# A change to a kernel

A Trainium2 kernel in raw Bass. Each change is traced through the code before it is run; then its result is given, and at the end why.

## The inputs

From the reference program:

~~~python
D_MODEL = 1024
BATCH = 1
SEQ = 512
DEPTH = 2
N_A_LAYERS = DEPTH // 2
N_B_LAYERS = DEPTH - N_A_LAYERS
D_FF = 4 * D_MODEL
NORM_EPS = 1e-6
NEG = -1e30
DIFF_HEAD_DIM = 64
DIFF_HEADS = D_MODEL // (2 * DIFF_HEAD_DIM)
Q_BLOCK = 128
REL_BUCKETS = 32
REL_MAX_DIST = 128
REL_HEADS = 2 * DIFF_HEADS
NSA_HEAD_DIM = 64
NSA_HEADS = D_MODEL // NSA_HEAD_DIM
NSA_KV_HEADS = 4
NSA_GROUP = NSA_HEADS // NSA_KV_HEADS
CMP_LEN = 32
CMP_STRIDE = 16
CMP_HIDDEN = 256
SLC_LEN = 64
SLC_TOPK = 16
SLC_FORCED_LOCAL = 2
FORCE_BONUS = 1e4
WINDOW = 512
NSA_Q_BLOCK = 32
NSA_IN_COLS = NSA_HEADS * NSA_HEAD_DIM + 3 * NSA_HEADS
KV_COLS = 6 * NSA_KV_HEADS * NSA_HEAD_DIM
DEPTH_2 = 1
D_MIX = D_MODEL
SSD_WIDTH = D_MIX // 2
SSD_HEAD_DIM = 64
SSD_HEADS = SSD_WIDTH // SSD_HEAD_DIM
SSD_GROUPS = 2
SSD_STATE = 128
SSD_CONV = 4
SSD_CHUNK = 128
ATTN_WIDTH = D_MIX // 4
ATTN_HEAD_DIM = 64
ATTN_HEADS = ATTN_WIDTH // ATTN_HEAD_DIM
ATTN_BLOCK = 128
CONV_KERNEL = 31
N_EXPERT_GROUPS = 4
def setup_inputs(seed=0):
    out = dict(first_inputs(seed))
    for name, value in second_inputs(seed + 1).items():
        if name != "x":
            out[name + "_2"] = value
    return out
def setup_inputs(seed=0):
    import zlib
    import numpy as np
    out = dict(_drawn_inputs(seed))
    spreads = {}
    factors = {'attn_norm': 4.241,
     'a_subln': 5.806,
     'kv_ada_b': 6.801,
     'kv_norm': 8.0,
     'cmp_pos': 4.323,
     'norm_mix_g_2': 5.763,
     'ssd_conv_b_2': 6.833,
     'ssd_d_2': 64.0,
     'ssd_norm_g_2': 8.0,
     'fox_f_bias_2': 48.872,
     'fox_norm_g_2': 8.0,
     'cm_conv_b_2': 8.0,
     'cm_ln_g_2': 8.0,
     'cm_ln_b_2': 8.0,
     'norm_ffn_g_2': 5.463,
     'b_router_group_2': 8.0,
     'b_router_expert_2': 8.0,
     'final_norm_g_2': 8.287}
    for name, (base, spread) in spreads.items():
        noise = np.random.default_rng([zlib.crc32(name.encode()), seed]).standard_normal(out[name].shape)
        drawn = base * np.exp(spread * noise) if base else spread * noise
        out[name] = __import__('jax').numpy.asarray(drawn.astype(out[name].dtype))
    for name, factor in factors.items():
        out[name] = (out[name] * factor).astype(out[name].dtype)
    return out
~~~

## The kernel

This version passes the check below. Parts that the changes do not touch are left out, as marked.

~~~python
import math
from contextlib import ExitStack
import numpy as np
import concourse.bass as bass
from concourse import mybir
F32 = mybir.dt.float32
I32 = mybir.dt.int32
U32 = mybir.dt.uint32
ACT = mybir.ActivationFunctionType
ALU = mybir.AluOpType
AX = mybir.AxisListType
P = 128
# ... lines 13 to 15 left out
KT = D // P
# ... lines 17 to 79 left out
    def __init__(self, eng, sem, base=0):
        self.eng, self.sem, self.base, self.n = eng, sem, base, 0
# ... lines 82 to 94 left out
    def sem(self, name):
        s = self.stack.enter_context(self.nc.semaphore(name))
        self.sems.append(s)
        return s
# ... lines 99 to 140 left out
    return dve.scalar_tensor_tensor(w, w, 1.0, row, ALU.mult, ALU.mult, accum_out=out)
# ... lines 142 to 153 left out
def phase_start(nc, m):
    with Phase(nc) as ph:
        sem = ph.sem
        small, consts, xin, sig, chn, cond_in, cond_ok, mod_done, bias_mm, bias_sb, lamc, sqd, paired, summed, rooted, inverse = (
            sem(s) for s in ("small", "consts", "xin", "sig", "chn", "cond_in", "cond_ok", "mod_done",
                             "bias_mm", "bias_sb", "lamc", "sqd", "paired", "summed", "rooted", "inverse"))
# ... lines 160 to 164 left out
        with nc.Block(no_gpsimd_drain=True) as block:
# ... lines 166 to 177 left out
            def _(act):
                act.wait_ge(small, 16)
                act.activation(sg, m.vec[:, 0:16], ACT.Exp, scale=-1.0).then_inc(sig, 1)
# ... lines 181 to 185 left out
                act.activation(crow.rearrange("p (b n) -> p b n", b=2), m.ps[:, 1:3, :], ACT.Copy).then_inc(cond_ok, 1)
# ... lines 187 to 191 left out
                act.activation(m.st[:, 0:NT], m.ps[:, 3:3 + NT, 0], ACT.Sqrt, bias=m.eps[:, 0:1], scale=1.0 / D
                               ).then_inc(rooted, 1)
            @block.vector
            def _(dve):
# ... lines 196 to 225 left out
                dve.reciprocal(m.st[:, 0:NT], m.st[:, 0:NT]).then_inc(inverse, 1)
# ... lines 227 to 231 left out
            def _(pe):
# ... lines 233 to 251 left out
                pe.wait_ge(inverse, 1)
# ... lines 253 to 273 left out
def square_rows(m, act, sq, scale, j, freed, sqd, tile=None):
# ... lines 275 to 277 left out
    if scale is None:
        act.activation(sq.at(j), m.xT[:, f, :], ACT.Square).then_inc(sqd, 1)
    else:
        act.activation(sq.at(j), m.xT[:, f, :], ACT.Square, scale=scale[:, f:f + 1]).then_inc(sqd, 1)
# ... lines 282 to 300 left out
def scale_rows(m, dve, outs, scaled, tiles=range(KT)):
    for j, (_, out) in enumerate(outs):
        for k in tiles:
            dve.scalar_tensor_tensor(out[:, k, :], m.xT[:, k, :], m.gain[:, 8 * j + k:8 * j + k + 1], m.ps[:, 7, :],
                                     ALU.mult, ALU.mult).then_inc(scaled, 1)
def shift_rows(act, outs, scaled, h_ok):
    for j, (shift, out) in enumerate(outs):
        for k in range(KT):
            act.wait_ge(scaled, KT * j + k + 1)
# ... lines 310 to 321 left out
def phase_diff(nc, m):
# ... lines 323 to 335 left out
    st = take(14592, 64)
# ... lines 337 to 350 left out
    with Phase(nc) as ph:
        sem = ph.sem
# ... lines 353 to 357 left out
        inverse, spread, normed, first_out, first_sb, sums_ok = (sem(x) for x in (
            "inverse", "spread", "normed", "first_out", "first_sb", "sums_ok"))
# ... lines 360 to 363 left out
        with nc.Block(no_gpsimd_drain=True) as block:
# ... lines 365 to 385 left out
            def _(pe):
# ... lines 387 to 399 left out
                def project(h, j, k0, k1):
                    n = weights(h)
                    w = m.ring[:, n % RING, :].rearrange("p (k n) -> p k n", k=8)
                    if k0 == 0:
# ... lines 404 to 406 left out
                        elif j == 2:
# ... lines 408 to 410 left out
                        elif j == 1:
# ... lines 412 to 423 left out
                def scores(h, i):
# ... lines 425 to 428 left out
                    for mm in range(2):
# ... lines 430 to 434 left out
                        elif i < 3:
# ... lines 436 to 441 left out
                def finish(h):
# ... lines 443 to 461 left out
                    for kt in range(NT):
                        if kt == 0:
                            pe.wait_ge(tr_a, 2 * h + 1)
                        elif kt == 1:
                            pe.wait_ge(tr_d, h + 1)
                        elif kt == 2:
# ... lines 468 to 471 left out
                def head_norm(n):
                    pe.wait_ge(inverse, 1)
                    if n == 0:
                        pe.wait_ge(tr_a, 2 * norming - 1)
                    elif n == 1:
# ... lines 477 to 480 left out
                def first_product(p):
# ... lines 482 to 484 left out
                    elif p == 2:
# ... lines 486 to 532 left out
            def _(act):
                def q_evac(h):
                    act.wait_ge(proj, 3 * h + 1)
                    act.activation(blocks(qs[:, h % 2, :]), blocks(m.ps[:, 2, :])[:, :, ::-1], ACT.Copy, scale=SCALE
                                   ).then_inc(q_sb, 1)
                def v_evac(h):
# ... lines 539 to 541 left out
                    act.activation(vs, m.ps[:, 4, :], ACT.Copy).then_inc(v_sb, 1)
                def vt_evac(h):
# ... lines 544 to 546 left out
                    act.activation(vt[:, h % 2, :], m.ps[:, 2, :], ACT.Copy).then_inc(v_tok, 1)
                def exps(h, i):
                    for mm in range(2):
                        act.wait_ge(biased, place(h, i, mm) + 1)
                        e = ex[:, mm, off[i]:off[i] + (i + 1) * P]
                        act.activation(e, e, ACT.Exp, scale=-1.0, bias=mx[:, mm, i:i + 1],
                                       accum_out=sm[:, mm, i:i + 1]).then_inc(expd, 1)
                def first_copy(c):
                    act.wait_ge(first_out, 2 * c + 2)
                    act.activation(begun_p1(m)[:, 512 * c:512 * (c + 1)], m.ps[:, out_bank(2 * c), :], ACT.Copy).then_inc(first_sb, 1)
                def output(h):
                    act.wait_ge(pv, h + 1)
                    act.activation(oT[:, h, :], m.ps[:, 4, :], ACT.Copy).then_inc(o_sb, 1)
# ... lines 560 to 562 left out
                for k in range(KT):
                    if k >= 2:
                        act.wait_ge(first_done, 2 * k - 2)
                    act.activation(m.gain[:, k:k + 1], m.mod0[:, 8 + k:9 + k], ACT.Identity, scale=fl(m, "attn_norm0")[:, k:k + 1],
# ... lines 567 to 572 left out
                    act.activation(m.hT[:, k, :], m.hT[:, k, :], ACT.Identity, scale=m.gain[:, k:k + 1], bias=m.mod0[:, k:k + 1]
# ... lines 574 to 577 left out
                for h in range(heads):
# ... lines 579 to 595 left out
                    for c in (0, 2):
# ... lines 597 to 599 left out
                        act.activation(aT[:, koff[c]:koff[c] + width[c]], m.ps[:, landing[c], 0:width[c]], ACT.Copy
# ... lines 601 to 609 left out
            def _(dve):
# ... lines 611 to 654 left out
                for h in range(heads):
# ... lines 656 to 686 left out
                    if h == rooting:
                        dve.wait_ge(rooted, 1)
                        dve.reciprocal(m.st[:, 0:NT * early], m.st[:, 0:NT * early]).then_inc(inverse, 1)
# ... lines 690 to 725 left out
def phase_residual(nc, m, name, actT, gate, gains, parts=(), silu=()):
# ... lines 727 to 752 left out
    with Phase(nc) as ph:
        sem = ph.sem
# ... lines 755 to 757 left out
        added, sqd, freed, summed, rooted, inverse, chn = (sem(x) for x in ("added", "sqd", "freed", "summed", "rooted", "inverse", "chn"))
# ... lines 759 to 761 left out
        with nc.Block(no_gpsimd_drain=True) as block:
# ... lines 763 to 769 left out
            def _(pe):
# ... lines 771 to 773 left out
                def ready(k):
# ... lines 775 to 778 left out
                def product(name, p, a, b, k0=None):
                    for k in range(4):
                        if k0 is not None:
                            ready(k0 + k)
# ... lines 783 to 840 left out
                pe.wait_ge(inverse, 1)
                spread_rows(m, pe, m.ps[:, 7, :], m.st[:, 0:NT])
            @block.scalar
            def _(act):
# ... lines 845 to 848 left out
                for h in range(0 if begun else 2):
                    act.wait_ge(prod, order_of("P1", 2 * h + 1))
                    act.activation(p1_all[:, 2 * H * h:2 * H * (h + 1)], m.ps[:, 2 * h, :], ACT.Copy).then_inc(p1_ok, 1)
# ... lines 852 to 859 left out
                act.activation(m.st[:, 0:NT], m.ps[:, 0, 0:NT], ACT.Sqrt, bias=m.eps[:, 0:1], scale=1.0 / D).then_inc(rooted, 1)
            @block.vector
            def _(dve):
# ... lines 863 to 879 left out
                def joined(j, f, h, a, b, done):
# ... lines 881 to 885 left out
                for j, (gain, scale) in enumerate(gains):
                    dve.scalar_tensor_tensor(m.gain[:, 8 * j:8 * j + 8], scale, 1.0, gain, ALU.add, ALU.mult)
# ... lines 888 to 902 left out
                for p, (c, q) in enumerate(pairs):
# ... lines 904 to 914 left out
                    joined(4 * p, f, 0, p1, out_of("P2", p), c11_ok)
# ... lines 916 to 920 left out
                    joined(4 * p + 1, g, 1, u3, out_of("P5", p), c22_ok)
                    dve.wait_ge(prod, order_of("P4", p))
                    joined(4 * p + 2, g, 0, u3, out_of("P4", p), c21_ok)
# ... lines 924 to 926 left out
                    joined(4 * p + 3, f, 1, u4, out_of("P3", p), c12_ok)
                    dve.sem_inc(added, 1)
                dve.wait_ge(rooted, 1)
                dve.reciprocal(m.st[:, 0:NT], m.st[:, 0:NT]).then_inc(inverse, 1)
def phase_mlp(nc, m, name1, name2, shift, gate, cvec, mod_out, mod_bias, width, gains, inner=None):
# ... lines 932 to 994 left out
    with Phase(nc) as ph:
        sem = ph.sem
# ... lines 997 to 1002 left out
        added, mod2_done, chn2, sqd, freed, sqd2, freed2, summed, whole, rooted, inverse = (
            sem(s) for s in ("added", "mod2_done", "chn2", "sqd", "freed", "sqd2",
                             "freed2", "summed", "whole", "rooted", "inverse"))
        weighed = sem("weighed")
# ... lines 1007 to 1010 left out
        with nc.Block(no_gpsimd_drain=True) as block:
# ... lines 1012 to 1025 left out
            def _(pe):
# ... lines 1027 to 1122 left out
                for s in range(2, len(steps) - 2):
# ... lines 1124 to 1131 left out
                    if s == 24:
# ... lines 1133 to 1135 left out
                        else:
                            pe.wait_ge(freed2, 3)
                            pe.wait_ge(weighed, 1)
# ... lines 1139 to 1151 left out
                pe.wait_ge(inverse, 1)
                spread_rows(m, pe, m.ps[:, 7, :], m.st[:, 0:NT])
            @block.scalar
            def _(act):
# ... lines 1156 to 1162 left out
                act.activation(crow.rearrange("p (b n) -> p b n", b=2), m.ps[:, 5:7, :], ACT.Copy).then_inc(cond_ok, 1)
                for i, (c, q) in enumerate(pairs):
# ... lines 1165 to 1168 left out
                    act.activation(p1, place(i, "P1"), ACT.Copy).then_inc(p1_ok, 1)
# ... lines 1170 to 1177 left out
                for half in range(2):
# ... lines 1179 to 1181 left out
                    act.activation(v1, m.ps[:, bank["P1"], :], ACT.Copy).then_inc(v1_ok, 1)
# ... lines 1183 to 1189 left out
                if inner is None:
                    act.wait_ge(summed, 4)
                    act.activation(m.st[:, 0:NT], sums_at[:, 0, :], ACT.Sqrt, bias=m.eps[:, 0:1], scale=1.0 / D).then_inc(rooted, 1)
                else:
                    act.wait_ge(whole, 1)
                    act.activation(m.st[:, 0:NT], m.st[:, 0:NT], ACT.Sqrt, bias=m.eps2[:], scale=1.0 / D).then_inc(rooted, 1)
                    act.activation(m.st[:, NT:2 * NT], m.st[:, NT:2 * NT], ACT.Sqrt, bias=m.eps[:, 0:1], scale=1.0 / D
                                   ).then_inc(rooted, 1)
            @block.vector
            def _(dve):
# ... lines 1200 to 1279 left out
                def joined(f, h):
# ... lines 1281 to 1289 left out
                def outputs(half):
# ... lines 1291 to 1304 left out
                    joined(f + 2, 1)
# ... lines 1306 to 1308 left out
                    joined(f, 0)
# ... lines 1310 to 1312 left out
                    joined(f + 2, 0)
# ... lines 1314 to 1317 left out
                    joined(f, 1)
# ... lines 1319 to 1322 left out
                if inner is not None:
# ... lines 1324 to 1328 left out
                    dve.tensor_tensor(factors[:, :, 1], inner, inner, ALU.mult).then_inc(weighed, 1)
# ... lines 1330 to 1344 left out
                for j, (gain, scale) in enumerate(gains):
                    g = m.gain[:, 8 * j:8 * j + 8]
                    ins = dve.scalar_tensor_tensor(g, scale, 1.0, gain, ALU.add, ALU.mult)
# ... lines 1348 to 1356 left out
                dve.reciprocal(m.st[:, 0:NT], m.st[:, 0:NT]).then_inc(inverse, 1)
# ... lines 1358 to 1360 left out
def phase_cmp(nc, m):
# ... lines 1362 to 1368 left out
    with Phase(nc) as ph:
        sem = ph.sem
# ... lines 1371 to 1382 left out
        with nc.Block(no_gpsimd_drain=True) as block:
# ... lines 1384 to 1448 left out
            def _(act):
                shift_rows(act, outs, hs, h_ok)
                copies(act, lambda o, i: act.activation(o, i, ACT.Copy), 1)
                act.wait_ge(gl, 1)
                act.wait_ge(zeroed, 4)
                for half in range(2):
                    rows = slice(64 * half, 64 * half + 48)
                    act.activation(blocks(m.tmp[rows, 0:T]), blocks(m.ps[rows, 4, :])[:, :, ::-1], ACT.Copy).then_inc(logits, 1)
# ... lines 1457 to 1483 left out
def phase_nsa(nc, m):
# ... lines 1485 to 1519 left out
    with Phase(nc) as ph:
        sem = ph.sem
        (proj, q_sb, k_sb, v_sb, score, biased, expd, inv, scaled, tr, tr_a, tr_d, vtr, v_tok, pv, omm, o_sb, cscore,
         cs_in, cmax, cexp, cready, ctr, pct_sb, chn) = (
            sem(s) for s in ("proj", "q_sb", "k_sb", "v_sb", "score", "biased", "expd", "inv", "scaled", "tr", "tr_a",
# ... lines 1525 to 1529 left out
        with nc.Block(no_gpsimd_drain=True) as block:
# ... lines 1531 to 1548 left out
            def _(pe):
                def piece(g, v, k0, k1):
# ... lines 1551 to 1554 left out
                    elif k0 == 0:
# ... lines 1556 to 1558 left out
                        elif v == 0:
                            pe.wait_ge(q_sb, 2 * g)
                            pe.wait_ge(v_tok, g)
                        elif v == 1:
                            pe.wait_ge(q_sb, 2 * g + 1)
                        elif v == 2:
# ... lines 1565 to 1579 left out
                def scores(n, which):
# ... lines 1581 to 1584 left out
                    for i in which:
                        for h in range(2):
                            if i >= 2 and n >= 2:
                                pe.wait_ge(turned_in[h], 3 * (n - 2) + i % 2 + 2)
                            elif i >= 2 and n:
                                pe.wait_ge(biased, place(n - 1, i - 2, h) + 1)
                            elif i < 2:
# ... lines 1592 to 1605 left out
                def transposes(n):
                    e = ex[n % 2]
                    pe.wait_ge(scaled, 8 * n + 8)
# ... lines 1609 to 1650 left out
                def first_product(p):
# ... lines 1652 to 1656 left out
                    elif p == 2:
# ... lines 1658 to 1691 left out
            def _(act):
                def evac(g, v):
# ... lines 1694 to 1696 left out
                    if j < 2:
                        act.activation(blocks(qs[:, g % 2, j, :]), blocks(m.ps[:, spot(g, v), :])[:, :, ::-1], ACT.Copy, scale=SCALE
                                       ).then_inc(q_sb, 1)
                    else:
                        if j == 2 and g:
                            act.wait_ge(vtr, g)
                        act.activation(vT[64 * (j - 2):64 * (j - 2) + 64, :], m.ps[64:128, spot(g, v), :], ACT.Copy).then_inc(v_sb, 1)
                def v_evac(g):
                    act.wait_ge(vtr, g + 1)
                    act.activation(vt[:, g % 2, :, :], m.ps[:, 7, :].rearrange("p (k n) -> p k n", k=NT),
                                   ACT.Copy).then_inc(v_tok, 1)
                def exps(n, which):
                    for i in which:
                        for h in range(2):
                            act.wait_ge(biased, place(n, i, h) + 1)
                            e = ex[n % 2][:, h, off[i]:off[i] + (i + 1) * P]
                            act.activation(e, e, ACT.Exp, scale=-1.0, bias=mx[:, n % 2, h, i:i + 1],
                                           accum_out=sm[:, n % 2, h, i:i + 1]).then_inc(expd, 1)
                def first_copy(c):
                    act.wait_ge(first_out, 2 * c + 2)
                    act.activation(begun_p1(m)[:, 512 * c:512 * (c + 1)], m.ps[:, 7, :], ACT.Copy).then_inc(first_sb, 1)
# ... lines 1718 to 1722 left out
                for n in range(units):
# ... lines 1724 to 1738 left out
                    for c in range(3):
# ... lines 1740 to 1742 left out
                        act.activation(aT[:, 0, koff[c]:koff[c] + width[c]], m.ps[:, landing(c, 0), 0:width[c]],
                                       ACT.Copy).then_inc(tr_a, 1)
                    if v == 1:
# ... lines 1746 to 1748 left out
                        act.activation(pcT, m.ps[:, 4, :], ACT.Copy).then_inc(pct_sb, 1)
                    if n == units - 1:
                        first_copy(1)
                    if v % 2 == 1:
                        p2 = v // 2
                        act.wait_ge(omm, 2 * g + p2 + 1)
                        act.activation(m.oT[:, 2 * g + p2, :], m.ps[:, 6, :], ACT.Copy).then_inc(o_sb, 1)
            @block.vector
            def _(dve):
# ... lines 1758 to 1777 left out
                def scale(n):
# ... lines 1779 to 1786 left out
                    for i in range(NT):
                        for h in range(2):
                            e = ex[n % 2][:, h, off[i]:off[i] + (i + 1) * P]
                            dve.tensor_scalar(e, e, rc[:, n % 2, h, i:i + 1], None, ALU.mult).then_inc(scaled, 1)
# ... lines 1791 to 1814 left out
                for n in range(units):
# ... lines 1816 to 1821 left out
                    scale(n)
# ... lines 1823 to 1848 left out
def phase_mix(nc, m):
# ... lines 1850 to 1900 left out
    with Phase(nc) as ph:
        sem = ph.sem
        (hs, h_ok, x_spread, vrows, dtf_in, vread, tile_in, ev_a, u_in, padded, conv, sig, ready, expd, summed, ac, decayed,
         chn) = (sem(s) for s in (
            "hs", "h_ok", "x_spread", "vrows", "dtf_in", "vread", "tile_in", "ev_a", "u_in", "padded", "conv", "sig", "ready",
            "expd", "summed", "ac", "decayed", "chn"))
        xt, rb, er_ok, msk, dexp, xd, bt, btc, cbt, cpr, mready, yd, st, stn, fin = (sem(s) for s in (
            "xt", "rb", "er_ok", "msk", "dexp", "xd", "bt", "btc", "cbt", "cpr", "mready", "yd", "st", "stn", "fin"))
        nbs, nbc, score, biased, fexp, inv, scaled, tr, tr_a, tr_d, pv, o_sb = (sem(s) for s in (
            "nbs", "nbc", "score", "biased", "fexp", "inv", "scaled", "tr", "tr_a", "tr_d", "pv", "o_sb"))
# ... lines 1911 to 1916 left out
        with nc.Block(no_gpsimd_drain=True) as block:
# ... lines 1918 to 1925 left out
            def _(pe):
                def piece(n, k0, k1):
                    c, j = n // 4 + 1, n % 4
                    chunk, full, val = ring_chunk(m, at + c)
                    if k0 == 0:
# ... lines 1931 to 1934 left out
                        elif n in (5, 7):
                            pe.wait_ge(u_in, n // 2 - 1)
                        elif n in (4, 6):
                            pe.wait_ge(ev_a, n // 2 - 1)
                        elif 8 <= n < 14:
                            pe.wait_ge(ev_a, n - 5)
                        elif 14 <= n < 17:
                            pe.wait_ge(ev_a, n - 3)
                        elif n >= 17:
# ... lines 1944 to 2000 left out
                def scores(n, which):
                    pe.wait_ge(ev_a, 12 + 2 * n)
                    for i in which:
                        for h in range(2):
# ... lines 2005 to 2007 left out
                            elif n == 0 and i == 2:
                                pe.wait_ge(fin, 4)
                            elif i >= 2:
# ... lines 2011 to 2018 left out
                def transposes(n):
                    pe.wait_ge(scaled, 8 * n + 8)
                    for c, kts in enumerate(turned):
                        for h in range(2):
                            if n:
                                pe.wait_ge(turned_in[h], 3 * (n - 1) + c + 1)
                            elif c:
# ... lines 2026 to 2063 left out
                pe.wait_ge(ready, 2)
# ... lines 2065 to 2124 left out
            def _(act):
                def raw_row(j):
                    act.wait_ge(tile_in, 5 + j)
                    act.activation(raw[:, j, 3:515], m.ps[:, tile_bank(4 + j), :], ACT.Copy).then_inc(ev_a, 1)
# ... lines 2129 to 2131 left out
                def query_key(n):
                    act.wait_ge(tile_in, n + 1)
                    out = (kk if n % 2 else q)[:, (n - 12) // 2, :]
                    act.activation(out, m.ps[:, tile_bank(n), :], ACT.Copy, scale=1.0 if n % 2 else SCALE).then_inc(ev_a, 1)
                def decays(n):
# ... lines 2137 to 2147 left out
                    act.activation(btok[:, n % 2, :], m.ps[:, 4, 0:P], ACT.Copy).then_inc(btc, 1)
                def key_row(h, bank):
                    act.wait_ge(nbs, h + 1)
                    act.activation(nb[h], m.ps[:, bank, :], ACT.Copy).then_inc(nbc, 1)
                def z_row(j):
# ... lines 2153 to 2155 left out
                    act.activation(zt[:, j % 2, :], m.ps[:, 0, :], ACT.Tanh, scale=0.5).then_inc(tz, 1)
                def exps(n):
                    for i in rows:
                        for h in range(2):
                            act.wait_ge(biased, place(n, i, h) + 1)
                            row = ex[n][:, h, off[i]:off[i] + (i + 1) * P]
                            act.activation(row, row, ACT.Exp, scale=-1.0, bias=mx[:, n, h, i:i + 1],
                                           accum_out=sm[:, n, h, i:i + 1]).then_inc(fexp, 1)
                def copies(n):
                    for c in range(3):
# ... lines 2166 to 2168 left out
                        act.activation(aT[0][:, koff[c]:koff[c] + width[c]], m.ps[:, landing(c, 0), 0:width[c]],
                                       ACT.Copy).then_inc(tr_a, 1)
# ... lines 2171 to 2177 left out
                act.wait_ge(ready, 1)
# ... lines 2179 to 2181 left out
                act.activation(v[:, :, :], m.ps[:, 2:6, 0:256], ACT.Copy).then_inc(vread, 1)
# ... lines 2183 to 2224 left out
                act.activation(m.oT[:, 4, :], m.ps[:, 1, :], ACT.Copy).then_inc(o_sb, 1)
# ... lines 2226 to 2235 left out
                act.activation(m.oT[:, 5, :], m.ps[:, 1, :], ACT.Copy).then_inc(o_sb, 1)
                act.wait_ge(stat, 1)
                act.activation(m.st[:, 0:16], m.ps[:, 0, 0:16], ACT.Sqrt, bias=m.eps[:, 0:1], scale=1.0 / 256).then_inc(rooted, 1)
            @block.vector
            def _(dve):
# ... lines 2241 to 2307 left out
                def scale(n):
# ... lines 2309 to 2311 left out
                    for i in range(NT):
                        for h in range(2):
                            row = ex[n][:, h, off[i]:off[i] + (i + 1) * P]
                            dve.tensor_scalar(row, row, rc[:, n, h, i:i + 1], None, ALU.mult).then_inc(scaled, 1)
# ... lines 2316 to 2339 left out
                dve.tensor_tensor(e, e, m.dtf, ALU.min).then_inc(ready, 1)
# ... lines 2341 to 2352 left out
                dve.tensor_tensor(da, d[:, :, 0:8], an[:, None, :].to_broadcast([P, NT, 8]), ALU.mult).then_inc(ready, 1)
# ... lines 2354 to 2414 left out
                scale(0)
# ... lines 2416 to 2418 left out
                scale(1)
# ... lines 2420 to 2427 left out
def load_order():
# ... lines 2429 to 2436 left out
    for t in range(BLOCKS):
        if t + 1 < BLOCKS - 1:
            stages += [("g", t + 1), ("u", t + 1)]
        elif t + 1 == BLOCKS:
# ... lines 2441 to 2472 left out
def phase_route(nc, m):
# ... lines 2474 to 2509 left out
    with Phase(nc) as ph:
        sem = ph.sem
# ... lines 2512 to 2521 left out
        with nc.Block(no_gpsimd_drain=True) as block:
# ... lines 2523 to 2591 left out
            def _(act):
                shift_rows(act, outs, hs, h_ok)
                act.wait_ge(gate_in, 1)
                act.activation(gate_rows(m).rearrange("p (b n) -> p b n", b=2), m.ps[:, 4:6, :], ACT.Copy).then_inc(gate_ok, 1)
                act.wait_ge(eg, 1)
                act.activation(ge, ge, ACT.Exp).then_inc(expd, 1)
                for i in range(NT):
                    act.wait_ge(tr, i + 1)
                    act.activation(rows[:, i, :].rearrange("p (b n) -> p b n", b=2), m.ps[:, 4 + 2 * (i % 2):6 + 2 * (i % 2), :],
                                   ACT.Copy).then_inc(ev, 1)
# ... lines 2602 to 2605 left out
                for h in range(2):
                    act.wait_ge(xpick, h + 1)
                    act.activation(xt0[:, 512 * h:512 * h + 512], m.ps[:, 4 + h, :], ACT.Copy).then_inc(xa, 1)
                act.wait_ge(second_turned, 1)
                act.activation(xt1[:, 0:512], m.ps[:, 0, :], ACT.Copy).then_inc(second_kept, 1)
# ... lines 2611 to 2723 left out
                c1.link(dve.tensor_reduce(bex, cmp, AX.X, ALU.add))
                c1.link(dve.tensor_scalar(bex, bex, float(EXPERTS - 1), None, ALU.min))
                c1.link(dve.tensor_copy(m.bexp[:, 0:OVER], bex))
                c1.link(dve.tensor_copy(m.bexp[:, OVER:OVER + 1], incl[:, EXPERTS - 1:EXPERTS]))
                dve.wait_ge(second_turned, 1)
                dve.tensor_copy(xt1[:, 512:1024], m.ps[:, 1, :]).then_inc(second_kept, 1)
            @block.sync
            def _(sp):
                for i in range(HELD_EARLY, WBUF + 1):
                    if LOADS[i][2] >= PINNED:
                        sp.wait_ge(ordered, 1)
                    if i == 7:
                        sp.wait_ge(tr, NT)
                    elif i == 8:
                        sp.wait_ge(xpick, 2)
                        sp.wait_ge(m.written, 16 * NT)
                    elif i == WBUF:
                        sp.wait_ge(gate_used, 1)
                    load_expert(m, sp, i)
            @block.gpsimd
            def _(pool):
                pool.wait_ge(m.written, 16 * NT)
                pool.wait_ge(xpick, 2)
                pool.wait_ge(slotted, 1)
                for t in (1, 2):
                    gather_rows(m, pool, gathered_rows(m)[t % 2], PLACES[t]).then_inc(m.xin[t % 2], 16)
def phase_experts(nc, m):
    b = m.big
    bufs = weight_buffers(m)
    two = lambda o, n: b[:, o:o + 2 * n].rearrange("p (s n) -> p s n", s=2)
    xb = gathered_rows(m)
    xt = expert_rows(m)
    hid = [m.vec[:, D:D + 512], m.rs[:]]
    unused = CON["tri_ones"][0] + D
    ht = [m.zero[:], m.con[:, unused:unused + 512]]
    y = two(12288, 1024)
    ident = con(m, "ident")
    spread = m.tmp[:, 0:T]
    last = BLOCKS - 1
    yrows = [bufs[j].rearrange("p (i n) -> p i n", i=NT) for j in FREE]
    with Phase(nc) as ph:
        sem = ph.sem
        xtr, xa, xd, g_ok, u_ok, sil, hid_ok, htr, ht_ok, da, dn, ya, yb = (sem(x) for x in (
            "xtr", "xa", "xd", "g_ok", "u_ok", "sil", "hid_ok", "htr", "ht_ok", "da", "dn", "ya", "yb"))
        turned, kept, spread_ok, loose, placed, joined = (sem(x) for x in (
            "turned", "kept", "spread_ok", "loose", "placed", "joined"))
        yo = [sem(f"yo{j}") for j in range(2)]
        yin = [sem(f"yin{j}") for j in range(NT)]
        tail = FinalNorm(m, sem)
        def weights(kind, t):
            return [i for i, x in enumerate(LOADS) if x[:2] == (kind, t)]
        with nc.Block(no_gpsimd_drain=True) as block:
            @block.sync
            def _(sp):
                stage = {"g": g_ok, "u": u_ok, "d": dn}
                for i in range(WBUF + 1, len(LOADS)):
                    kind, t, _ = LOADS[HOMES[i][2]]
                    if t or kind == "d":
                        sp.wait_ge(stage[kind], t + 1)
                    load_expert(m, sp, i)
                sp.wait_ge(xtr, last)
                sp.dma_start(final_gain(m), m.d_final).then_inc(m.gain_in, 16)
                sp.wait_ge(dn, last)
                for s in range(2):
                    sp.wait_ge(yo[s], 16 * ((last + 1 - s) // 2))
                for i in range(NT):
                    for j in range(2):
                        sp.dma_start(yrows[j][:, i, :], m.d_yt[j * T + i * P:j * T + (i + 1) * P, :]).then_inc(yin[i], 16)
                tail.store(sp, 0)
            @block.gpsimd
            def _(pool):
                pool.wait_ge(m.zfill, 32)
                for t in range(BLOCKS):
                    if 3 <= t + 2 < BLOCKS:
                        pool.wait_ge(xtr, t + 1)
                        gather_rows(m, pool, xb[t % 2], PLACES[t + 2]).then_inc(m.xin[t % 2], 16)
                    if t < last:
                        pool.wait_ge(ya, t + 1)
                        pool.wait_ge(yb, t + 1)
                        col = BLOCKS + OVER + PLACES[t]
# ... lines 2804 to 2809 stand in the diff
                    own = [(i, HOMES[i]) for i in weights(kind, t)]
                    steps = KT if width == 512 else 4
                    for _, (j, times, _) in own:
                        pe.wait_ge(m.wfull[j], 16 * times)
                    for c, out in enumerate(outs):
                        for k in range(steps):
                            for h, (_, (j, _, _)) in enumerate(own):
                                a, z = (0, P) if len(own) == 1 else (64 * h, 64 * h + 64)
                                ins = pe.matmul(out[a:z, :], left[:, k * P + a:k * P + z],
                                                bufs[j][:, k * width + c * 512:k * width + (c + 1) * 512],
                                                start=(k == 0), stop=(k == steps - 1))
                        if len(outs) == 2 and c == 0:
                            ins.then_inc(da, 1)
                    return ins
                def front(t):
                    s = t % 2
                    if t >= 2:
                        pe.wait_ge(m.xin[s], 16 * ((t + 1) // 2))
                        if t >= 3:
                            pe.wait_ge(kept, min(t - 2, KT))
                        for k in range(KT):
                            ins = pe.transpose(m.ps[:, k // 4, (k % 4) * P:(k % 4 + 1) * P], xb[s][:, k * P:(k + 1) * P], ident)
                        ins.then_inc(xtr, 1)
                    pe.wait_ge(xa, t + 1)
                    pe.wait_ge(xd, t + 1)
                    for j, (kind, done) in enumerate((("g", g_ok), ("u", u_ok))):
                        product(kind, t, [m.ps[:, 2 + 2 * s + j, :]], xt[:, s, :], 512).then_inc(done, 1)
                def down(t):
                    s = t % 2
                    pe.wait_ge(hid_ok, t + 1)
                    for k in range(4):
                        ins = pe.transpose(m.ps[:, 0, k * P:(k + 1) * P], hid[s][:, k * P:(k + 1) * P], ident)
                    ins.then_inc(htr, 1)
                    if 1 <= t <= KT:
                        for i in range(NT):
                            ins = pe.transpose(m.ps[:, 1, i * P:(i + 1) * P], m.xT[:, t - 1, i * P:(i + 1) * P], ident)
                        ins.then_inc(turned, 1)
                    pe.wait_ge(ht_ok, t + 1)
                    if t:
                        pe.wait_ge(ya, t)
                        pe.wait_ge(yb, t)
                    product("d", t, [m.ps[:, 6, :], m.ps[:, 7, :]], ht[s], D).then_inc(dn, 1)
                for done, n in ((xtr, 2), (g_ok, 1), (u_ok, 1)):
                    pe.sem_inc(done, n)
                for t in range(BLOCKS):
                    if 1 <= t + 1 < last:
                        front(t + 1)
                    elif t == last:
                        front(t)
                    down(t)
                pe.wait_ge(spread_ok, 1)
                for i in range(NT):
                    for h, done in enumerate((ya, yb)):
                        pe.wait_ge(done, BLOCKS)
                        by_pe = i == NT - 1
                        if by_pe:
                            pe.wait_ge(yin[i], 32)
                            for j in range(2):
                                pe.matmul(m.ps[:, 2 * i + h, :], ident, yrows[j][:, i, h * 512:(h + 1) * 512], start=(j == 0), stop=False)
                        pe.matmul(m.ps[:, 2 * i + h, :], spread[:, i * P:(i + 1) * P], y[:, last % 2, h * 512:(h + 1) * 512],
                                  start=not by_pe, stop=True).then_inc(loose, 1)
            @block.scalar
            def _(act):
                def x_half(t):
                    act.wait_ge(xtr, t + 1)
                    act.activation(xt[:, t % 2, 0:512], m.ps[:, 0, :], ACT.Copy).then_inc(xa, 1)
                def gate(t):
                    act.wait_ge(g_ok, t + 1)
                    act.activation(hid[t % 2], m.ps[:, 2 + 2 * (t % 2), :], ACT.Silu).then_inc(sil, 1)
                def hid_turned(t):
                    act.wait_ge(htr, t + 1)
                    act.activation(ht[t % 2], m.ps[:, 0, :], ACT.Copy).then_inc(ht_ok, 1)
                act.sem_inc(xa, 2)
                act.wait_ge(m.zfill, 32)
                gate(0)
                for t in range(last - 1):
                    if t:
                        x_half(t + 1)
                    hid_turned(t)
                    gate(t + 1)
                hid_turned(last - 1)
                x_half(last)
                gate(last)
                hid_turned(last)
                tail.root_table(act)
                tail.squares(act, joined, 0)
            @block.vector
            def _(dve):
                c1 = Chain(dve, placed)
                def x_half(t):
                    dve.wait_ge(xtr, t + 1)
                    dve.tensor_copy(xt[:, t % 2, 512:1024], m.ps[:, 1, :]).then_inc(xd, 1)
                def product(t):
                    s = t % 2
                    dve.wait_ge(u_ok, t + 1)
                    dve.wait_ge(sil, t + 1)
                    dve.tensor_tensor(hid[s], hid[s], m.ps[:, 3 + 2 * s, :], ALU.mult).then_inc(hid_ok, 1)
                def tile_turned(t):
                    if 1 <= t <= KT:
                        dve.wait_ge(turned, t)
                        dve.tensor_copy(m.xT[:, t - 1, :], m.ps[:, 1, :]).then_inc(kept, 1)
                def rows_out(t):
                    s = t % 2
                    if 2 <= t:
                        dve.wait_ge(yo[s], 16 * (t // 2))
                    for h, done in enumerate((ya, yb)):
                        dve.wait_ge((da, dn)[h], t + 1)
                        dve.scalar_tensor_tensor(y[:, s, h * 512:(h + 1) * 512], m.ps[:, 6 + h, :],
                                                 m.wt[:, PLACES[t]:PLACES[t] + 1], gate_rows(m)[:, h * 512:(h + 1) * 512],
                                                 ALU.mult, ALU.mult).then_inc(done, 1)
                dve.sem_inc(xd, 2)
                product(0)
                for i in range(NT):
                    ins = dve.tensor_scalar(spread[:, i * P:(i + 1) * P], con(m, "iota"), float(i * P),
                                            m.xf[:, PLACES[last]:PLACES[last] + 1], ALU.add, ALU.is_equal)
                ins.then_inc(spread_ok, 1)
                for t in range(last - 1):
                    product(t + 1)
                    tile_turned(t)
                    if t + 2 < last:
                        x_half(t + 2)
                    rows_out(t)
                rows_out(last - 1)
                x_half(last)
                product(last)
                for n in range(2 * NT - 2):
                    if n == 2:
                        rows_out(last)
                    i, j = divmod(n, 2)
                    dve.wait_ge(yin[i], 32)
                    c1.link(dve.tensor_tensor(token_rows(m, i), token_rows(m, i), yrows[j][:, i, :].rearrange(
                        "p (k q) -> p k q", k=KT), ALU.add))
                for i in range(NT):
                    for h in range(2):
# ... lines 2944 to 2950 stand in the diff
    return [m.tmp[:, D:2 * D], m.vec[:, 0:D]]
def gather_rows(m, pool, out, place):
    return pool.indirect_dma_start(out, None, m.d_xt, bass.IndirectOffsetOnAxis(ap=m.idx[:, place:place + 1], axis=0),
                                   bounds_check=T - 1, oob_is_err=False)
def gate_rows(m):
    at = CON["tri_ones"][0]
    return m.con[:, at:at + D]
def final_gain(m):
    return gathered_rows(m)[(BLOCKS - 2) % 2]
def token_rows(m, i):
    return m.xT[:, :, i * P:(i + 1) * P]
def add_rows(m, dve, i, h):
    own = m.xT[:, 4 * h:4 * h + 4, i * P:(i + 1) * P]
    return dve.tensor_tensor(own, own, m.ps[:, 2 * i + h, :].rearrange("p (k q) -> p k q", k=4), ALU.add)
class FinalNorm:
# ... lines 2966 to 2971 stand in the diff
    def squares(self, act, joined, before):
        m = self.m
        for i in range(NT):
            act.wait_ge(joined, before + 2 * i + 2)
            act.activation(m.tmp[:, D:2 * D].rearrange("p (k q) -> p k q", k=KT), token_rows(m, i), ACT.Square,
                           accum_out=m.st[:, i:i + 1]).then_inc(self.squared, 1)
# ... lines 2978 to 2996 stand in the diff
    bufs = weight_buffers(m)[0:2] + [m.oT[:].rearrange("p k t -> p (k t)")]
    x, y = gathered_rows(m)[BLOCKS % 2 ^ 1], b[:, 10240:11264]
    xt, hid, ht, spread = b[:, 14336:15360], b[:, 12288:12800], b[:, 13312:13824], m.tmp[:, 0:T]
    ident = con(m, "ident")
    with Phase(nc) as ph:
        sem = ph.sem
        xtr, xa, xd, g_ok, u_ok, sil, hid_ok, htr, ht_ok, dn, ya, yb, xin, spread_ok, loose, joined = (sem(s) for s in (
            "xtr", "xa", "xd", "g_ok", "u_ok", "sil", "hid_ok", "htr", "ht_ok", "dn", "ya", "yb", "xin", "spread_ok",
            "loose", "joined"))
        wfull = [sem(f"wover{j}") for j in range(3)]
        tail = FinalNorm(m, sem)
        with nc.Block(no_gpsimd_drain=True) as block:
            @block.sync
            def _(sp):
                for n in range(OVER):
                    e = sp.value_load(m.bexp[0:1, n:n + 1], min_val=0, max_val=EXPERTS - 1)
                    if n:
                        sp.wait_ge(dn, n)
                    for j, w in enumerate((m.d_gate, m.d_up, m.d_down)):
                        sp.dma_start(bufs[j], w[bass.ds(e, 1), :, :].rearrange("o p n -> p (o n)")).then_inc(wfull[j], 16)
                sp.wait_ge(m.stored, 16 * NT)
                tail.store(sp, 1)
                sp.wait_ge(m.stored, 32 * NT)
            @block.gpsimd
            def _(pool):
                for n in range(OVER):
                    if n:
                        pool.wait_ge(xtr, n)
                    gather_rows(m, pool, x, BLOCKS + n).then_inc(xin, 16)
            @block.tensor
            def _(pe):
                for n in range(OVER):
                    pe.wait_ge(xin, 16 * (n + 1))
                    if n:
                        pe.wait_ge(joined, 2 * NT * n)
                    for k in range(KT):
                        ins = pe.transpose(m.ps[:, k // 4, (k % 4) * P:(k % 4 + 1) * P], x[:, k * P:(k + 1) * P], ident)
                    ins.then_inc(xtr, 1)
                    pe.wait_ge(xa, n + 1)
                    pe.wait_ge(xd, n + 1)
                    for j, done in ((0, g_ok), (1, u_ok)):
                        pe.wait_ge(wfull[j], 16 * (n + 1))
                        for k in range(KT):
                            ins = pe.matmul(m.ps[:, 2 + j, :], xt[:, k * P:(k + 1) * P], bufs[j][:, k * 512:(k + 1) * 512],
                                            start=(k == 0), stop=(k == KT - 1))
                        ins.then_inc(done, 1)
                    pe.wait_ge(hid_ok, n + 1)
                    for k in range(4):
                        ins = pe.transpose(m.ps[:, 0, k * P:(k + 1) * P], hid[:, k * P:(k + 1) * P], ident)
                    ins.then_inc(htr, 1)
                    pe.wait_ge(ht_ok, n + 1)
                    pe.wait_ge(wfull[2], 16 * (n + 1))
                    for k in range(4):
                        for h in range(2):
                            ins = pe.matmul(m.ps[:, 6 + h, :], ht[:, k * P:(k + 1) * P],
                                            bufs[2][:, k * D + h * 512:k * D + (h + 1) * 512], start=(k == 0), stop=(k == 3))
                    ins.then_inc(dn, 1)
                    pe.wait_ge(spread_ok, n + 1)
                    for i in range(NT):
                        for h, done in enumerate((ya, yb)):
                            pe.wait_ge(done, n + 1)
                            pe.matmul(m.ps[:, 2 * i + h, :], spread[:, i * P:(i + 1) * P], y[:, h * 512:(h + 1) * 512],
                                      start=True, stop=True).then_inc(loose, 1)
            @block.scalar
            def _(act):
                for n in range(OVER):
                    act.wait_ge(xtr, n + 1)
                    act.activation(xt[:, 0:512], m.ps[:, 0, :], ACT.Copy).then_inc(xa, 1)
                    act.wait_ge(g_ok, n + 1)
                    act.activation(hid[:, :], m.ps[:, 2, :], ACT.Silu).then_inc(sil, 1)
                    act.wait_ge(htr, n + 1)
                    act.activation(ht[:, :], m.ps[:, 0, :], ACT.Copy).then_inc(ht_ok, 1)
                tail.squares(act, joined, 2 * NT * (OVER - 1))
            @block.vector
            def _(dve):
                for n in range(OVER):
                    place = BLOCKS + n
                    dve.wait_ge(xtr, n + 1)
                    dve.tensor_copy(xt[:, 512:1024], m.ps[:, 1, :]).then_inc(xd, 1)
                    if n:
# ... lines 3077 to 3088 left out
                    for i in range(NT):
                        for h in range(2):
                            if n:
                                dve.wait_ge(joined, 2 * NT * n)
                            dve.wait_ge(loose, 2 * NT * n + 2 * i + h + 1)
                            add_rows(m, dve, i, h).then_inc(joined, 1)
                dve.wait_ge(m.stored, 16 * NT)
                for i in range(NT):
                    tail.scaled(dve, i, 1)
# ... lines 3098 to 3107 left out
def build(nc, A, out=None, upto=99, debug=None):
# ... lines 3109 to 3112 left out
    m.d_xt = nc.dram_tensor("token_rows", (T, D), F32).ap()
# ... lines 3114 to 3119 left out
    with ExitStack() as ctx:
# ... lines 3121 to 3142 left out
        m.gain_in = ctx.enter_context(nc.semaphore("gain_in"))
# ... lines 3144 to 3146 left out
        m.xin = [ctx.enter_context(nc.semaphore(f"xin{j}")) for j in range(2)]
# ... lines 3148 to 3161 left out
        m.st = sb("st", [P, 32])
# ... lines 3163 to 3220 left out
    I = {k: np.asarray(v) for k, v in I.items()}
# ... lines 3222 to 3341 left out
    A = {name[3:]: nc.dram_tensor(name, a.shape, mybir.dt.from_np(a.dtype), kind="ExternalInput").ap()
         for name, a in arrays.items()}
# ... lines 3344 to 3347 left out
~~~

## The check

Each version is built for the chip and then run in the instruction-level simulator with its race detector on. The run must end, and the outputs must be finite and agree with the reference within bounds. A version can fail by a data race, a semaphore race, a deadlock, NaN or inf, wrong values, a read of memory that it has not written, or a refusal by the build. The simulator fills memory that was never written with NaN and refuses most reads of bytes that still belong to an earlier tile.

## Change 1, to the kernel above

~~~diff
--- before.py
+++ after.py
@@ -2804,6 +2804,7 @@
                         pool.indirect_dma_start(m.d_yt, bass.IndirectOffsetOnAxis(ap=m.idx[:, col:col + 1], axis=0),
                                                 y[:, t % 2, :], None, bounds_check=2 * T - 1, oob_is_err=False
                                                 ).then_inc(yo[t % 2], 16)
+                tail.first_weighed(pool, joined)
             @block.tensor
             def _(pe):
                 def product(kind, t, outs, left, width):
@@ -2944,7 +2945,7 @@
                         dve.wait_ge(loose, 2 * i + h + 1)
                         add_rows(m, dve, i, h).then_inc(joined, 1)
                     if i == 2:
-                        tail.scaled(dve, 0, 0)
+                        tail.inverted(dve, 0)
                 for i in range(1, NT):
                     tail.scaled(dve, i, 0)
 def gathered_rows(m):
@@ -2966,6 +2967,7 @@
     def __init__(self, m, sem):
         self.m = m
         self.squared, self.rooted, self.inverse, self.ready = (sem(x) for x in ("squared", "rooted", "inverse", "ready"))
+        self.weighed, self.first_ready = sem("weighed"), sem("first_ready")
         self.out = m.ring[:, (N_STREAM + 1) % RING, :].rearrange("p (i n) -> p i n", i=NT)
     def root_table(self, act):
         act.activation(self.m.st[:, 4:5], self.m.st[:, 4:5], ACT.Sqrt)
@@ -2978,19 +2980,36 @@
             act.wait_ge(self.squared, i + 1)
             act.activation(m.st[:, i:i + 1], m.st[:, i:i + 1], ACT.Sqrt, bias=m.eps[:, 0:1], scale=1.0 / D
                            ).then_inc(self.rooted, 1)
-    def scaled(self, dve, i, again):
+            if i == 2 and not before:
+                act.wait_ge(self.weighed, 1)
+                act.wait_ge(self.inverse, 1)
+                act.activation(self.out[:, 0, :], self.out[:, 0, :], ACT.Copy, scale=m.st[:, 0:1]).then_inc(self.first_ready, 1)
+    def first_weighed(self, pool, joined):
+        m = self.m
+        pool.wait_ge(m.gain_in, 16)
+        pool.wait_ge(joined, 2)
+        pool.tensor_tensor(self.out[:, 0, :].rearrange("p (k q) -> p k q", k=KT), token_rows(m, 0),
+                           final_gain(m).rearrange("p (k q) -> p k q", k=KT), ALU.mult).then_inc(self.weighed, 1)
+    def inverted(self, dve, i):
         m = self.m
         dve.wait_ge(self.rooted, i + 1)
         dve.reciprocal(m.st[:, i:i + 1], m.st[:, i:i + 1]).then_inc(self.inverse, 1)
+    def scaled(self, dve, i, again):
+        m = self.m
+        self.inverted(dve, i)
         dve.wait_ge(self.inverse, i + 1)
-        if i == 0:
-            dve.wait_ge(m.gain_in, 16)
+        dve.wait_ge(m.gain_in, 16)
         dve.scalar_tensor_tensor(self.out[:, i, :].rearrange("p (k q) -> p k q", k=KT), token_rows(m, i), m.st[:, i:i + 1],
                                  final_gain(m).rearrange("p (k q) -> p k q", k=KT), ALU.mult, ALU.mult).then_inc(self.ready, 1)
     def store(self, sp, again):
         m = self.m
         for i in range(NT):
-            sp.wait_ge(self.ready, i + 1)
+            if again:
+                sp.wait_ge(self.ready, i + 1)
+            elif i:
+                sp.wait_ge(self.ready, i)
+            else:
+                sp.wait_ge(self.first_ready, 1)
             sp.dma_start(m.d_out[i * P:(i + 1) * P, :], self.out[:, i, :]).then_inc(m.stored, 16)
 def phase_over_blocks(nc, m):
     b = m.big
~~~

### Trace

**Step 1. Hunks in order.**
- Pool block of `phase_experts`: `tail.first_weighed(pool, joined)` follows the block loop.
- DVE block: at `i == 2`, `tail.scaled(dve, 0, 0)` becomes `tail.inverted(dve, 0)`.
- `FinalNorm.__init__`: semaphores `weighed` and `first_ready`.
- `squares`: at `i == 2 and not before`, two waits and an in-place ACT Copy on `out[:, 0, :]` scaled by `m.st[:, 0:1]`.
- `first_weighed`: a Pool multiply of `token_rows(m, 0)` and `final_gain(m)` into `out[:, 0, :]`.
- `inverted` is split out of `scaled`; the `gain_in` wait now applies for every `i`.
- `store`: first-pass thresholds change; the second pass keeps `i + 1`.

**Step 2. Does Pool read finished rows of token tile 0?** DVE runs the six chained additions first. Then come `add_rows(m, dve, 0, 0)` with `joined` = 1 and `add_rows(m, dve, 0, 1)` with `joined` = 2. `token_rows(m, 0)` is `m.xT[:, :, 0:128]`, and the two additions cover k 0..3 and k 4..7. Only DVE increments `joined` in this phase, and the Trainium skill's PSUM page calls the VectorE queue strict FIFO. Pool's `pool.wait_ge(joined, 2)` therefore follows both halves. Later additions touch columns from 128 up. ACT's Square only reads the same rows. No write meets Pool's read.

**Step 3. The gain operand.** `final_gain` is `gathered_rows(m)[(BLOCKS - 2) % 2]`, which is either `m.tmp[:, D:2*D]` or `m.vec[:, 0:D]`. ACT's Square writes `m.tmp[:, D:2*D]`, so is the gain there? `BLOCKS` is unprinted. In the earlier code the squares also ran before the gain was read by `scaled`, for all four tiles in part. With the gain in `tmp`, Square would have destroyed it and made outputs wrong in a version said to pass, so index 1 (`vec`) is implied. `hid[0]` starts at `vec` column D and does not overlap. Pool itself waits `m.gain_in` for 16, the full DMA count for the single load. The gain is landed and stable.

**Step 4. The destination slot, written earlier than before.** `out` is a ring slot. Formerly DVE wrote row 0 after `loose` reached 6; Pool may now write after `joined` = 2, hence after `loose` = 2. Could PE still read weights there? PE issues `down(last)` before any spread matmul, and matmuls complete in program order, so all weight reads precede `loose` = 1. Could the slot be one of the `yrows` buffers? Its row 0 would be loaded by `yin[0]` and read by DVE in n = 0 and 1, both before the `joined` increments; PE reads only row 3 of `yrows`. Row 0 of `out` has the same column range as row 0 of such a buffer, so even that aliasing is ordered. Weight loads into the slot have landed, since every product waits on `m.wfull`. The earlier write has no open reader.

**Step 5. Operand rules on Pool.** Each of the three operands is `[128, 8, 128]` fp32 in SBUF, one tensor written and two read; no PSUM appears. Every pattern steps one row in dim 0. Start addresses are four-byte multiples. Pool's last instructions before it are indirect scatters from `y`, which this multiply does not touch. The shared port with DVE costs time only.

**Step 6. ACT trips.** The printed line before the hunk is the Square, and the `squared` wait has the same indentation, so Square and Sqrt share one loop.
- i = 0: `joined` ≥ 2, Square, `squared` = 1, Sqrt, `rooted` = 1.
- i = 1: `joined` ≥ 4, `rooted` = 2.
- i = 2: `joined` ≥ 6, `rooted` = 3, then waits `weighed` ≥ 1 and `inverse` ≥ 1, then Copy, `first_ready` = 1.
- i = 3: `joined` ≥ 8, `rooted` = 4.

DVE after `joined` = 6 runs `inverted(dve, 0)`: `rooted` ≥ 1 is already supplied by trip 0, giving `inverse` = 1. DVE then adds i = 3 and reaches `joined` = 8. `scaled(1)`, `scaled(2)` and `scaled(3)` wait for `rooted` 2, 3 and 4. The fourth needs ACT past its new waits, which depend on Pool (`gain_in`, `joined` 2) and on `inverse` = 1, both earlier. There is no cycle.

**Step 7. Can ACT's `inverse` wait be met by another increment?** DVE alone increments it, in the order 0, 1, 2, 3 on one queue. The first increment is the reciprocal of column 0. Later reciprocals write columns 1..3, while ACT reads column 0. Column 0's Sqrt precedes its reciprocal through `rooted` ≥ 1. `weighed` has one increment and one waiter. These counts are unambiguous.

**Step 8. The Copy.** It reads and writes the same addresses elementwise, with a `[P, 1]` SBUF scale. The Trainium skill's ScalarE page allows per-partition pointer scales for an ACTIVATE and puts copy in every table set. Elsewhere the file uses a tensor scale with Square and Identity and a float scale with Copy; whether the builder objects to a tensor scale with Copy is not printed. Pool's write is ordered by `weighed`. The result is (x·g)·inv in place of (x·inv)·g, a rounding difference in fp32.

**Step 9. Stores.** First pass: i = 0 waits `first_ready` 1; i = 1, 2, 3 wait `ready` 1, 2, 3. DVE increments `ready` for tiles 1, 2, 3 only, so threshold i names tile i. Second pass: DVE calls `scaled` for i = 0..3 and the store waits 1..4. Both agree.

**Step 10. Second phase and `not before`.** `squares(act, joined, 2 * NT * (OVER - 1))` is zero if `OVER` were 1. ACT would then wait for a `weighed` that Pool never raises there. `OVER` is not printed, but the phase is written with `if n:` branches and `joined` thresholds of `2 * NT * n`, and `phase_route` fills a slice `m.bexp[:, 0:OVER]`, which point above one. With `OVER` ≥ 2 the branch is skipped. `gain_in` is made in `build`, and this phase already waited on it at i = 0, so repeating the wait for later tiles is harmless.

**Step 11. Phase end.** `no_gpsimd_drain=True` leaves Pool undrained, but its multiply is awaited by ACT, the Copy is awaited by SP, and the second phase waits `m.stored` at 16·NT before reusing `out`. Two more semaphores replace nothing; the phase's count stays modest against 256, though the exact total is unprinted.

**Step 12. Weighing.** No fault followed from the printed lines. The riskiest new access is Pool's early write of `out[:, 0, :]`, closed by `pool.wait_ge(joined, 2)` behind DVE's `loose` wait; ACT's in-place read is closed by `act.wait_ge(self.weighed, 1)`. Remaining doubt is `OVER` = 1 and the Copy's tensor scale. The forecast is a pass.

Verdict before the run: it passes the check (chance of passing: 88 in 100).

### Result

The version passed the check. It also gave the right result on a Trainium2 chip.

## Why change 1 passed

A near version was refused by the build:

~~~text
ValueError: I-15683: Engine Pool is invalid for TensorScalarPtr instruction. Must be DVE. A scalar_tensor_tensor runs only on the Vector engine (DVE), and the compiler refuses the program. Use nc.vector.scalar_tensor_tensor
  line 3195, in <lambda>: lambda: phase_experts(nc, m),
  line 2793, in phase_experts: @block.gpsimd
  line 2807, in _: tail.multiplied(pool, 0)
  line 2993, in multiplied: engine.scalar_tensor_tensor(self.out[:, i, :].rearrange("p (k q) -> p k q", k=KT), token_rows(m, i), m.st[:, i:i + 1],
~~~

From that version to this one (the hunks that bear on the fault; one other is left out):

~~~diff
--- before.py
+++ after.py
@@ -2805,5 +2805,5 @@
                                                 y[:, t % 2, :], None, bounds_check=2 * T - 1, oob_is_err=False
                                                 ).then_inc(yo[t % 2], 16)
-                tail.multiplied(pool, 0)
+                tail.first_weighed(pool, joined)
             @block.tensor
             def _(pe):
@@ -2980,4 +2981,14 @@
             act.activation(m.st[:, i:i + 1], m.st[:, i:i + 1], ACT.Sqrt, bias=m.eps[:, 0:1], scale=1.0 / D
                            ).then_inc(self.rooted, 1)
+            if i == 2 and not before:
+                act.wait_ge(self.weighed, 1)
+                act.wait_ge(self.inverse, 1)
+                act.activation(self.out[:, 0, :], self.out[:, 0, :], ACT.Copy, scale=m.st[:, 0:1]).then_inc(self.first_ready, 1)
+    def first_weighed(self, pool, joined):
+        m = self.m
+        pool.wait_ge(m.gain_in, 16)
+        pool.wait_ge(joined, 2)
+        pool.tensor_tensor(self.out[:, 0, :].rearrange("p (k q) -> p k q", k=KT), token_rows(m, 0),
+                           final_gain(m).rearrange("p (k q) -> p k q", k=KT), ALU.mult).then_inc(self.weighed, 1)
     def inverted(self, dve, i):
         m = self.m
@@ -2985,16 +2996,19 @@
         dve.reciprocal(m.st[:, i:i + 1], m.st[:, i:i + 1]).then_inc(self.inverse, 1)
     def scaled(self, dve, i, again):
+        m = self.m
         self.inverted(dve, i)
-        self.multiplied(dve, i)
-    def multiplied(self, engine, i):
-        m = self.m
-        engine.wait_ge(self.inverse, i + 1)
-        engine.wait_ge(m.gain_in, 16)
-        engine.scalar_tensor_tensor(self.out[:, i, :].rearrange("p (k q) -> p k q", k=KT), token_rows(m, i), m.st[:, i:i + 1],
+        dve.wait_ge(self.inverse, i + 1)
+        dve.wait_ge(m.gain_in, 16)
+        dve.scalar_tensor_tensor(self.out[:, i, :].rearrange("p (k q) -> p k q", k=KT), token_rows(m, i), m.st[:, i:i + 1],
                                  final_gain(m).rearrange("p (k q) -> p k q", k=KT), ALU.mult, ALU.mult).then_inc(self.ready, 1)
     def store(self, sp, again):
         m = self.m
         for i in range(NT):
-            sp.wait_ge(self.ready, i + 1)
+            if again:
+                sp.wait_ge(self.ready, i + 1)
+            elif i:
+                sp.wait_ge(self.ready, i)
+            else:
+                sp.wait_ge(self.first_ready, 1)
             sp.dma_start(m.d_out[i * P:(i + 1) * P, :], self.out[:, i, :]).then_inc(m.stored, 16)
 def phase_over_blocks(nc, m):
~~~

The place where it could most easily have broken is the work moved to Pool. The near version called `tail.multiplied(pool, 0)`, which issued `engine.scalar_tensor_tensor(...)` with the scalar `m.st[:, i:i + 1]`. The build refused it: "Engine Pool is invalid for TensorScalarPtr instruction. Must be DVE". That rule comes from the message.

This version splits the product. Pool runs `pool.tensor_tensor(...)` with `ALU.mult` on SBUF operands; the GPSIMD skill page describes `TENSOR_TENSOR` on that engine. The factor from `m.st[:, 0:1]` moves to ACT as `scale=m.st[:, 0:1]`, and the ScalarE page allows a per-partition pointer scale. The fused form stays on DVE in `scaled`, as in the passing kernel, where `scaled` was only ever given `dve`.

The split adds a handoff over `out[:, 0, :]`. `pool.wait_ge(joined, 2)` puts both `add_rows` of tile 0 first, and `pool.wait_ge(m.gain_in, 16)` puts the gain first. ACT waits for `weighed` and `inverse` at 1, and SP stores after `first_ready` at 1. `ready` now counts only tiles 1 to 3 in the first pass, so `sp.wait_ge(self.ready, i)` matches. Removing any of these waits was not run.

The trace in hindsight. Steps 2, 6, 7 and 9 decided it: `joined` 2 covers both halves of tile 0; the new waits in ACT's trip 2 need only Pool's `weighed` and the first `inverse`, both free of tile 3; `ready` reaches 3 for stores 1 to 3. Step 5 checked shape, memory and partition step, but never said why this opcode is legal on Pool, the point on which the near version fell. The result settles that, and Step 8's doubt about a tensor scale with Copy: build and chip accept it. Step 3 inferred the gain's place from the unprinted `BLOCKS`, and Step 10 rested on the unprinted `OVER`; the pass fits both inferences without printing either value. Step 11's semaphore total was also unprinted; the build accepted it.

To carry over. When a Vector instruction is moved to Pool, check that exact opcode: `scalar_tensor_tensor` is refused there while this `tensor_tensor` with `ALU.mult` on fp32 SBUF operands is accepted. When the work is then split across engines, recount each semaphore whose increments moved.
